# A change to a kernel

A Trainium2 kernel in raw Bass. Each change is traced through the code before it is run; then its result is given, and at the end why.

## The inputs

From the reference program:

~~~python
D_MODEL = 1024
BATCH = 1
SEQ = 256
DEPTH = 2
N_MIXERS = 3
CHUNK = 128
Q_BLOCK = 128
NORM_EPS = 1e-6
MEM_TOKENS = 256
MEM_HEADS = 4
MEM_HEAD_DIM = 128
MEM_WIDTH = MEM_HEADS * MEM_HEAD_DIM
GM_GROUPS = 8
GM_GROUP_DIM = 128
GM_WIDTH = GM_GROUPS * GM_GROUP_DIM
MLA_HEADS = 8
MLA_NOPE = 128
MLA_ROPE = 64
MLA_V = 128
MLA_Q_LORA = 768
MLA_KV_LORA = 256
ROPE_THETA = 10000.0
ML_HEADS = 4
ML_DV = 256
ML_DK = 128
CONV_K = 4
FF_DENSE = 2816
N_EXPERTS = 8
TOP_K = 2
FF_EXPERT = 1792
kernel_name = 'hybrid_gmlp_mla_mlstm_memory_moe_trunk'
~~~

The reference program's inputs, by name, type and shape:

~~~text
x: float32 [1, 256, 1024]
mem: float32 [1, 256, 1024]
positions: int32 [1, 256]
attn_norm: float32 [2, 1024]
mem_norm: float32 [2, 1024]
w_mem_kv: float32 [2, 1024, 1024]
ffn_norm: float32 [2, 1024]
final_norm: float32 [1024]
gm_w_in: float32 [1, 1024, 2560]
gm_v_norm: float32 [1, 1024]
gm_w_s: float32 [1, 8, 128, 128]
gm_b_s: float32 [1, 8, 128]
gm_w_out: float32 [1, 1536, 1024]
mla_w_in: float32 [1, 1024, 1600]
mla_q_norm: float32 [1, 768]
mla_w_uq: float32 [1, 768, 1536]
mla_kv_norm: float32 [1, 256]
mla_w_ukv: float32 [1, 256, 2048]
mla_w_out: float32 [1, 1536, 1024]
ml_w_in: float32 [0, 1024, 3592]
ml_conv_w: float32 [0, 4, 1024]
ml_conv_b: float32 [0, 1024]
ml_gate_b: float32 [0, 8]
ml_h_norm: float32 [0, 1024]
ml_w_out: float32 [0, 1536, 1024]
ff_w_gate: float32 [1, 1024, 2816]
ff_w_up: float32 [1, 1024, 2816]
ff_w_down: float32 [1, 2816, 1024]
moe_w_router: float32 [1, 1024, 8]
moe_b_router: float32 [1, 8]
moe_w_gate: float32 [1, 8, 1024, 1792]
moe_w_up: float32 [1, 8, 1024, 1792]
moe_w_down: float32 [1, 8, 1792, 1024]
~~~

## The kernel

This version passes the check below. Parts that the changes do not touch are left out, as marked.

~~~python
import numpy as np
import concourse.bass as bass
from concourse import mybir
from contextlib import ExitStack
F32 = mybir.dt.float32
F32R = mybir.dt.float32r
I32 = mybir.dt.int32
ALU = mybir.AluOpType
ACT = mybir.ActivationFunctionType
AX = mybir.AxisListType
P = 128
D = 1024
SEQ = 256
NT = SEQ // P
KD = D // P
# ... lines 16 to 24 left out
FHALF = FF // 2
FB = FHALF // P
FCH = FHALF // 4
E = 8
FE = 1792
EB = FE // P
ECH = FE // 2
EN = ECH // 2
EPS = 1e-6
MEM_SCALE = float(P) ** -0.5
MLA_SCALE = float(QK) ** -0.5
NEG = -1e30
# ... lines 37 to 42 stand in the diff
RAW, SPLIT = 3, 2
def two_pi_parts():
    parts, rest = [], TWO_PI
# ... lines 46 to 51 left out
def build(nc, x, mem, positions, attn_norm, mem_norm, w_mem_kv, ffn_norm, final_norm,
# ... lines 53 to 59 left out
    def add(w, k0, k, c0, n):
# ... lines 61 to 76 left out
    U_FF = []
    for h in range(2):
        gu = [(add(ff_w_gate[0], 0, KD, h * FHALF + c * FCH, FCH),
# ... lines 80 to 93 left out
    U_MOE = len(units)
    MU = 12
# ... lines 96 to 99 left out
        first, n = {}, 0
# ... lines 101 to 104 left out
    A_OF = numbered(("q0", 2), ("gv0", 1), ("k0", 2), ("v0", 1), ("gv1", 1), ("gu", 2), ("mix", 2),
# ... lines 106 to 114 left out
    A_FF = [A_OF["ff0"], A_OF["ff1"]]
# ... lines 116 to 119 left out
    A_MOE = A_OF["experts"]
    T_OF = numbered(("x0", 4), ("mem0", 4), ("ws", 2), ("att0", 8), ("u", 4), ("fn0", 4),
# ... lines 122 to 127 left out
    T_FH = [T_OF["fh0"], T_OF["fh1"]]
    T_C, T_ROPE = T_OF["c"], T_OF["rope"]
    T_MOE = T_OF["experts"]
# ... lines 131 to 136 stand in the diff
    LAT_GROUPS = [(t, hs, n) for i in (0, 4)
                  for t, hs, n in ((0, tuple(range(i, i + 4)), P),
                                   (1, (i, i + 1), SEQ), (1, (i + 2, i + 3), SEQ))]
# ... lines 140 to 148 left out
    with ctx:
        def sb(name, shape, dt=F32):
            return ctx.enter_context(nc.sbuf_tensor(name, shape, dt))
        def sem(name):
            return ctx.enter_context(nc.semaphore(name))
# ... lines 154 to 158 left out
        sel = sb("sel", [P, NT * P], F32R)
        selT = sb("selT", [P, NT * P], F32R)
        h = sb("h", [P, NT, D])
        R1 = sb("R1", [P, 2048])
        R2 = sb("R2", [P, 2048])
        R3 = sb("R3", [P, 4096])
        GB1 = sb("GB1", [P, D])
        GB2 = sb("GB2", [P, D])
        krT = sb("krT", [P, 2, SEQ])
        kr = sb("kr", [P, 2, NT, P])
        kraw = sb("kraw", [P, NT, ROPE])
        ident = sb("ident", [P, P])
# ... lines 171 to 189 left out
        wr = sb("wr", [P, KD, E])
        br = sb("br", [P, E])
        prio = sb("prio", [P, E])
        rt = sb("rt", [P, 12, NT, E])
# ... lines 194 to 201 stand in the diff
        S = [ctx.enter_context(nc.psum_tensor(f"S{b}", [P, 512], F32)) for b in range(2)]
        raw_full = [sem(f"raw_full{i}") for i in range(RAW)]
        blocks_in = [sem(f"blocks_in{i}") for i in range(RAW)]
        hi_done = sem("hi_done")
        lo_done = sem("lo_done")
        used = sem("used")
        t_done, s_done = sem("t_done"), sem("s_done")
        mixed_done, route_mm, scat_done = sem("mixed_done"), sem("route_mm"), sem("scat_done")
        a_free = [sem(f"a_free{i}") for i in range(2)]
        t_free = [sem(f"t_free{i}") for i in range(2)]
        s_free = [sem(f"s_free{i}") for i in range(2)]
        x_in = [sem(f"x_in{i}") for i in range(2)]
        mem_in, ws_in = sem("mem_in"), sem("ws_in")
        gb1_first, gb2_first = sem("gb1_first"), sem("gb2_first")
        gb1_in, gb2_in = sem("gb1_in"), sem("gb2_in")
        gbs_in, rope_in, rout_in, mem2_in = sem("gbs_in"), sem("rope_in"), sem("rout_in"), sem("mem2_in")
        consts, ones_set, gain_spread = sem("consts"), sem("ones_set"), sem("gain_spread")
        ssum_done = sem("ssum_done")
        rstd_done = sem("rstd_done")
        pool_step = sem("pool_step")
        xn_done = sem("xn_done")
        vss_done, vrs_done, vn_done = sem("vss_done"), sem("vrs_done"), sem("vn_done")
        max_done = sem("max_done")
        exp_done = sem("exp_done")
        prob_done = sem("prob_done")
        rope_ang, rope_cs, rope_done = sem("rope_ang"), sem("rope_cs"), sem("rope_done")
# ... lines 228 to 235 stand in the diff
        dve_step = sem("dve_step")
        out_done = sem("out_done")
        block = ctx.enter_context(nc.Block())
        xTv = [a[:, :].rearrange("p (k s) -> p k s", s=SEQ) for a in xT]
        wkv = [a[:, 0:FB * SEQ].rearrange("p (k s) -> p k s", s=SEQ) for a in wk]
        xg = [a[:, 0:KD * P] for a in xT]
# ... lines 242 to 247 stand in the diff
        memt = R2[:, :].rearrange("p (t d) -> p t d", t=NT)
        gv = memt
        qn = R2[:, :].rearrange("p (h s) -> p h s", h=HEADS)
        xnT = R2[:, :].rearrange("p (k s) -> p k s", k=KD)
        fsilu = R2[:, 0:NT * FCH].rearrange("p (t n) -> p t n", t=NT)
# ... lines 253 to 257 left out
        lv = R3[:, 2048:4096].rearrange("p (t n) -> p t n", t=NT)
        fhid = R3[:, 0:NT * FHALF].rearrange("p (t n) -> p t n", t=NT)
        esilu = R3[:, 0:ECH]
        ehid = R3[:, ECH:2 * ECH]
        wsr = R3[:, 0:1024].rearrange("p (g s) -> p g s", g=NG)
# ... lines 263 to 268 stand in the diff
        junk, junk_v, junk_end = R3[:, 3072:4096], R3[:, 2048:3072], R1[:, D:2 * D]
        mem_heads = [Heads(MEM_GROUPS, S_MEM[i], T_OF[f"att{i}"], last, KD, mv)
                     for i, last in enumerate((T_OF["att0"] + 7, T_OF["att1 last"]))]
# ... lines 272 to 280 left out
        def _(sp):
            def load(u, src):
                k, n = shape_of(u)
                at = (u % RAW) * UNIT
                if u >= RAW:
                    sp.wait_ge(lo_done, 2 * (u - RAW) + 2)
                dst = raw[:, at:at + k * n]
                if u in (U_QR, *U_UQ):
                    dst = dst.rearrange("p (k h c) -> p k h c", k=k, h=src.shape[2])
                    for kk in range(k):
                        done = raw_full if kk == k - 1 else blocks_in
                        sp.dma_start(dst[:, kk], src[:, kk]).then_inc(done[u % RAW], 16)
# ... lines 293 to 295 left out
            sp.dma_start(GB2[0:1, :], attn_norm[0:1, :]).then_inc(gb2_first, 16)
            for half in range(2):
                cols = slice(half * 512, (half + 1) * 512)
                sp.dma_start(h[:, :, cols], x[0][:, cols].rearrange("(t p) d -> p t d", p=P)
                             ).then_inc(x_in[half], 16)
            for u in range(3):
                load(u, units[u][0])
# ... lines 303 to 310 stand in the diff
                    k, n = moe_shape[j]
                    if j < 8:
                        w = (moe_w_gate, moe_w_up)[j // 2 % 2]
                        k0, c0 = 4 * (j % 2), ECH * (j // 4)
                    else:
                        w, k0, c0 = moe_w_down, 7 * ((j - 8) // 2), 512 * (j % 2)
                    src = w[0, bass.ds(e, 1), k0 * P:(k0 + k) * P, c0:c0 + n]
                    at = (u % RAW) * UNIT
                    sp.wait_ge(lo_done, ve * (2 * MU) + 2 * (u - RAW) + 2)
# ... lines 320 to 325 stand in the diff
            rounds = sp.value_load(nround[0:1, 0:1], min_val=E, max_val=2 * E)
            with sp.If(rounds > E):
                with sp.Fori(0, E) as e:
                    expert_loads(e, e + E)
            for t in range(NT):
                sp.wait_ge(xn_done, XN_OF["final"] + t + 1)
                sp.dma_start(out[0, t * P:(t + 1) * P, :], xn[:, t]).then_inc(out_done, 16)
            sp.wait_ge(out_done, 16 * NT)
        @block.tensor
        def _(pe):
# ... lines 336 to 339 left out
            def t_job(j):
                if j >= 2:
                    pe.wait_ge(t_free[j % 2], 2 * (j // 2))
                return T[j % 2]
            def s_job(j):
                if j >= 2:
                    pe.wait_ge(s_free[j % 2], j // 2)
                return S[j % 2]
            def split_ready(u, kk, it=0):
                k, n = shape_of(u)
                half = k * n // 2
                if kk == 0:
                    pe.wait_ge(lo_done, it * (2 * MU) + 2 * u + 1)
                if kk * n <= half < (kk + 1) * n:
                    pe.wait_ge(lo_done, it * (2 * MU) + 2 * u + 2)
# ... lines 355 to 358 left out
            def project(u, pair, acts, k0=0, first=True, final=True, before=None):
# ... lines 360 to 368 left out
                last.then_inc(used, 1)
# ... lines 370 to 379 left out
            def heads_T(u, j, acts, late=(), between=None):
                bank = a_job(j)[0]
# ... lines 382 to 387 left out
            def transposes(j, blocks):
                bank = t_job(j)
# ... lines 390 to 400 left out
            def attend(a, g, scores):
                if g + 1 < a.n:
                    t, hs, n = a.groups[g + 1]
                    bank = s_job(a.s0 + g + 1)
# ... lines 405 to 410 left out
                if g >= 1:
                    t, hs, n = a.groups[g - 1]
                    transposed(a.t_prob(g - 1))
                    bank = t_job(a.t_out(g - 1))
# ... lines 415 to 442 left out
            def nothing():
# ... lines 444 to 511 left out
            for hf in range(2):
                gu_units, down_units = U_FF[hf]
                j0, tj = A_FF[hf], T_FH[hf]
# ... lines 515 to 631 left out
            last.then_inc(route_mm, 1)
            pair = a_job(A_RT + 1)
            pe.wait_ge(mask_done, 1)
            mask = rt[:, 0]
            nc.tensor.matmul(pair[0][:, 0:E], tris[:, :], mask[:, 0, :], start=True, stop=True)
            nc.tensor.matmul(pair[1][:, 0:E], ones[:, :], mask[:, 0, :], start=True, stop=False)
            nc.tensor.matmul(pair[1][:, 0:E], tris[:, :], mask[:, 1, :], start=False, stop=True)
# ... lines 639 to 648 stand in the diff
                        for src in (xs[1], xs[0]):
                            for t in range(NT):
                                last = nc.tensor.matmul(bank[:, i * P:(i + 1) * P],
                                                        src[:, t, d * P:(d + 1) * P],
# ... lines 653 to 671 stand in the diff
                                                start=n == 0, stop=n == 1)
                    last.then_inc(scat_done, 1)
            def hidden_expert(ve, units4, j, before_second):
                pe.wait_ge(a_free[j % 2], ve * 4 + 2 * (j // 2))
                for n, u in enumerate(units4):
                    if n:
                        before_second()
                    for kk in range(4):
                        split_ready(u, kk, ve)
                        k = 4 * n + kk
                        stat = [a[:, k * P:(k + 1) * P] for a in xg]
                        for b in range(2):
                            mov = (part(hi, u, kk, b * EN, EN), part(lo, u, kk, b * EN, EN))
                            last = three(A[j % 2][b][:, 0:EN], stat, mov, k == 0, k == 7)
                    last.then_inc(used, 1)
            def hidden_T_expert(ve, c, tj):
                j = A_MOE + 2 * c + 1
# ... lines 689 to 705 stand in the diff
                    last = three(bank[:, :], [a[:, k * P:(k + 1) * P] for a in hT],
                                 (part(hi, u, kk, 0, 512), part(lo, u, kk, 0, 512)), k == 0, k == EB - 1)
                last.then_inc(used, 1)
            pe.wait_ge(route_done, 1)
            rounds = pe.value_load(nround[0:1, 0:1], min_val=E, max_val=2 * E)
            t1 = T_MOE + 2
# ... lines 712 to 746 stand in the diff
                return nc.scalar.activation(out, in_, ACT.Copy)
            def split(u, it=0):
                act.wait_ge(raw_full[u % RAW], it * (16 * MU // RAW) + 16 * (u // RAW + 1))
                if u in (U_QR, *U_UQ):
                    act.wait_ge(blocks_in[u % RAW], 16 * (QL // P - 1))
                if u >= SPLIT:
                    act.wait_ge(used, it * MU + u - SPLIT + 1)
                for i in range(2):
                    act_copy(piece(hi, SPLIT, u, i), piece(raw, RAW, u, i)).then_inc(hi_done, 1)
# ... lines 756 to 761 left out
            def t_bank(j, n=4):
                act.wait_ge(t_done, j + 1)
                return T[j % 2][:, 0:n * P].rearrange("p (k s) -> p k s", k=n)
            def t_hi(j, out, n=4):
                act_copy(out, t_bank(j, n)).then_inc(t_free[j % 2], 1)
# ... lines 767 to 769 left out
            def two_heads(u, j, out):
                act.wait_ge(used, u + 1)
                act_copy(out, A[j % 2][0][:, :].rearrange("p (h s) -> p h s", h=2)
                         ).then_inc(a_free[j % 2], 2)
            def attend(a, g, scale_of):
                if g + 1 < a.n:
# ... lines 776 to 778 left out
                    if g >= 1:
                        act.wait_ge(t_done, a.t_prob(g - 1) + 1)
# ... lines 781 to 785 left out
                    last.then_inc(s_free[gg % 2], 1)
                if 0 <= g < a.n:
                    j = a.t_prob(g)
                    if g >= 2:
                        act.wait_ge(t_done, a.t_out(g - 2) + 1)
                    act_copy(PPT[:, g % 2, :].rearrange("p (k s) -> p k s", k=4), t_bank(j)
                             ).then_inc(t_free[j % 2], 2)
# ... lines 793 to 800 left out
            def scaled(n, t):
                return rstd[:, n, t:t + 1]
# ... lines 803 to 815 left out
            def gelu(u, j, dst, i):
                act.wait_ge(used, u + 1)
                for t in range(NT):
                    nc.scalar.activation(dst[:, t, i * 512:(i + 1) * 512], A[j % 2][t][:, :], ACT.Gelu,
                                         scale=scaled(N_X[0], t)).then_inc(a_free[j % 2], 1)
# ... lines 821 to 868 left out
            for hf in range(2):
                gu_units, down_units = U_FF[hf]
                j0, tj = A_FF[hf], T_FH[hf]
                def hidden_hi(i, b0, n):
                    for t in range(NT):
                        t_hi(tj + 2 * i + t, wkv[0][:, b0:b0 + n, t * P:(t + 1) * P], n)
                for c in range(4):
# ... lines 876 to 881 left out
                    for t in range(NT):
                        nc.scalar.activation(fsilu[:, t, :], A[j % 2][t][:, 0:FCH], ACT.Silu,
                                             scale=scaled(N_FN[0], t)).then_inc(a_free[j % 2], 1)
# ... lines 885 to 916 left out
            for i, (c0, n) in enumerate(C_CHUNKS):
                j = A_C + i
                act.wait_ge(used, U_C[i] + 1)
                if c0 + n > D:
                    nc.scalar.activation(kraw[:, 0, :], A[j % 2][0][:, D - c0:n], ACT.Copy,
                                         scale=scaled(N_X[1], 0))
                    n = D - c0
                nc.scalar.activation(lat[:, 0, c0:c0 + n], A[j % 2][0][:, 0:n], ACT.Copy,
                                     scale=scaled(N_X[1], 0)).then_inc(a_free[j % 2], 1)
# ... lines 926 to 942 left out
            for i in range(2):
                u, j = U_UQ[i], A_UQ + 1 + i
                attend(att, 2 * i, mem_scale(1))
                act.wait_ge(used, u + 1)
# ... lines 947 to 950 left out
            def keys_values(i):
                u, j = U_UKV[i], A_UKV + 2 * i
                act.wait_ge(used, u + 1)
# ... lines 954 to 956 left out
                act_copy(lv[:, 0, i * 512:(i + 1) * 512], A[j % 2][0][:, :]).then_inc(a_free[j % 2], 1)
            act.wait_ge(s_done, S_MEM[1] + 4)
            keys_values(0)
            for t in range(NT):
                act_copy(qrT[:, :, t * P:(t + 1) * P], t_bank(T_ROPE + t)
                         ).then_inc(t_free[(T_ROPE + t) % 2], 2)
            j = T_ROPE + 2
            act.wait_ge(t_done, j + 1)
            act_copy(krT[:, :, :].rearrange("p b s -> p (b s)"), T[j % 2][:, :]).then_inc(t_free[j % 2], 2)
# ... lines 966 to 977 left out
            def router_in(half):
                for t in range(NT):
                    j = T_FN[1] + 2 * half + t
                    act_copy(xnT[:, 4 * half:4 * half + 4, t * P:(t + 1) * P], t_bank(j)
                             ).then_inc(t_free[j % 2], 2)
            router_in(0)
            residual_in(A_OUT[1])
            square_sums(N_FN[1], h)
            router_in(1)
            act.wait_ge(rstd_done, N_FN[1] + 1)
# ... lines 988 to 1004 stand in the diff
                j = A_MOE + 2 * c - 1
                act.wait_ge(a_free[j % 2], ve * 4 + 2 * (j // 2 + 1))
                j = A_MOE + 2 * c
                for b in range(2):
                    nc.scalar.activation(esilu[:, b * EN:(b + 1) * EN], A[j % 2][b][:, 0:EN], ACT.Silu
                                         ).then_inc(a_free[j % 2], 1)
# ... lines 1011 to 1054 stand in the diff
                                     accum_out=ssum[:, N_FINAL, t:t + 1]).then_inc(ssum_done, 1)
        @block.vector
        def _(dve):
            steps = [0]
            def step(ins):
                steps[0] += 1
                ins.then_inc(dve_step, 1)
                dve.wait_ge(dve_step, steps[0])
            def split(u, it=0):
                for i in range(2):
                    dve.wait_ge(hi_done, it * (2 * MU) + 2 * u + i + 1)
# ... lines 1066 to 1068 left out
            def normalise(n, src, dst, gain):
                dve.wait_ge(rstd_done, n + 1)
                for t in range(NT):
                    nc.vector.scalar_tensor_tensor(dst[:, t, :], src[:, t, :], rstd[:, n, t:t + 1],
                                                   gain[:, :], ALU.mult, ALU.mult).then_inc(xn_done, 1)
            def times_gain(half, gain):
                cols = slice(half * 512, (half + 1) * 512)
                times_row(half, gain[:, cols])
            def times_row(half, row):
                cols = slice(half * 512, (half + 1) * 512)
# ... lines 1079 to 1085 left out
            def t_lo(j, out, hi_part, n=4):
                dve.wait_ge(t_free[j % 2], 2 * (j // 2) + 1)
                nc.vector.tensor_tensor(out, T[j % 2][:, 0:n * P].rearrange("p (k s) -> p k s", k=n),
                                        hi_part.bitcast(F32), ALU.subtract).then_inc(t_free[j % 2], 1)
# ... lines 1090 to 1093 left out
            def maxima(a, g, scale_of, causal):
                if g + 1 < a.n:
                    t, hs, n = a.groups[g + 1]
                    gg = a.s0 + g + 1
                    bank = S[gg % 2][:, :].rearrange("p (h s) -> p h s", h=len(hs))
# ... lines 1099 to 1256 left out
            for hf in range(2):
                gu_units, down_units = U_FF[hf]
                j0, tj = A_FF[hf], T_FH[hf]
                def hidden_lo(i, b0, n):
                    for t in range(NT):
                        hi_part, lo_part = [a[:, b0:b0 + n, t * P:(t + 1) * P] for a in wkv]
                        t_lo(tj + 2 * i + t, lo_part, hi_part, n)
# ... lines 1264 to 1351 left out
            for i in range(2):
# ... lines 1353 to 1358 left out
                dve.wait_ge(used, u + 1)
# ... lines 1360 to 1364 left out
            def keys_values(i):
                u, j = U_UKV[i], A_UKV + 2 * i
                dve.wait_ge(used, u + 1)
# ... lines 1368 to 1389 left out
            times_gain(0, GB1)
            split(c0 + 2)
# ... lines 1392 to 1399 stand in the diff
            j = A_RT
            dve.wait_ge(rstd_done, N_FN[1] + 1)
            dve.wait_ge(rout_in, 32)
            dve.wait_ge(route_mm, 1)
# ... lines 1404 to 1408 left out
            pr = prio[:, :].unsqueeze(1).to_broadcast([P, NT, E])
# ... lines 1410 to 1417 left out
            nc.vector.tensor_tensor(r1[:, 2, :], r1[:, 1, :], r1[:, 0, :], ALU.subtract).then_inc(rt_exp_in, 1)
            nc.vector.tensor_tensor(mask, oh1, oh2, ALU.add).then_inc(mask_done, 1)
            for t in range(NT):
                dve.wait_ge(xs_hi, t + 1)
                nc.vector.scalar_tensor_tensor(xs[1][:, t, :], xn[:, t, :], rstd[:, N_FN[1], t:t + 1],
                                               xs[0][:, t, :].bitcast(F32), ALU.mult, ALU.subtract
                                               ).then_inc(xs_done, 1)
# ... lines 1425 to 1466 stand in the diff
                                            ALU.mult).then_inc(a_free[ju % 2], 1)
# ... lines 1468 to 1523 stand in the diff
                                               GB2[:, :], ALU.mult, ALU.mult).then_inc(xn_done, 1)
        @block.gpsimd
        def _(pool):
            steps = [0]
            def step(ins):
                steps[0] += 1
                ins.then_inc(pool_step, 1)
                pool.wait_ge(pool_step, steps[0])
            def gain(dst, vector, done, n=D):
                pool.dma_start(dst, vector.partition_broadcast(P)).then_inc(done, 16)
            def inverse_rms(out, sums, n_values, done, cols):
                step(nc.gpsimd.tensor_scalar(out, sums, 1.0 / n_values, EPS, ALU.mult, ALU.add))
                nc.gpsimd.tensor_tensor(out, out, mhalf[:, 0:cols], ALU.pow).then_inc(done, 1)
# ... lines 1537 to 1547 left out
            step(nc.gpsimd.affine_select(out=tris[:, :], in_=tris[:, :], pattern=[[1, P]],
                                         compare_op=ALU.is_gt, fill=0.0, base=0, channel_multiplier=-1))
            step(nc.gpsimd.affine_select(out=cmask[:, :], in_=cmask[:, :], pattern=[[-1, P]],
                                         compare_op=ALU.is_ge, fill=NEG, base=0, channel_multiplier=1))
            nc.gpsimd.iota(prio[:, :], pattern=[[-1, E]], base=E, channel_multiplier=0,
# ... lines 1553 to 1558 stand in the diff
                           allow_slow_non_contiguous=True).then_inc(gbs_in, 16)
            pool.dma_start(posi[:, :], positions.rearrange("a (t p) -> p (a t)", p=P),
# ... lines 1561 to 1584 left out
            pool.wait_ge(t_done, T_ROPE + 2)
            gain(GB1[:, :], ffn_norm[1], gb1_in)
            pool.wait_ge(t_done, T_FN[1])
            gain(GB2[:, :], final_norm, gb2_in)
# ... lines 1589 to 1597 stand in the diff
INPUTS = ["x", "mem", "positions", "attn_norm", "mem_norm", "w_mem_kv", "ffn_norm", "final_norm",
          "gm_w_in", "gm_v_norm", "gm_w_s", "gm_b_s", "gm_w_out",
# ... lines 1600 to 1613 left out
    got = run_bass_kernel_spmd(nc, [arrays], core_ids=[0])
    return got.results[0]["out_0"]
~~~

## The check

Each version is built for the chip and then run in the instruction-level simulator with its race detector on. The run must end, and the outputs must be finite and agree with the reference within bounds. A version can fail by a data race, a semaphore race, a deadlock, NaN or inf, wrong values, a read of memory that it has not written, or a refusal by the build. The simulator fills memory that was never written with NaN and refuses most reads of bytes that still belong to an earlier tile.

## Change 1, to the kernel above

~~~diff
--- before.py
+++ after.py
@@ -37,6 +37,8 @@
 MAGIC = 12582912.0
 TWO_PI = 2 * np.pi
 CAT = KD + MH
+BLOCKS = 2 * E + 1
+PER_T, PER_S = 6, 2
 C_CHUNKS = ((0, 384), (384, 352), (736, 352))
 OUT_ROWS = (KD, 0, 4)
 UNIT = 3584
@@ -131,6 +133,10 @@
     S_MEM = [0, 4]
     S_LAT = 8
     S_MOE = 14
+    xg_rows = nc.dram_tensor("xg_rows", (BLOCKS, P, D), F32, kind="Internal").ap()
+    y_rows = nc.dram_tensor("y_rows", (BLOCKS, P, D), F32, kind="Internal").ap()
+    xg_flat = xg_rows.rearrange("b p d -> (b p) d")
+    y_flat = y_rows.rearrange("b p d -> (b p) d")
     XN_OF = numbered(("x0", 4), ("mem0", 2), ("fn0", 4), ("mem1", 2), ("x1", 4), ("fn1", 4), ("final", NT))
     N_MEM, N_X, N_FN, N_CQ, N_CKV, N_FINAL = (0, 3), (1, 4), (2, 7), 5, 6, 8
     MEM_GROUPS = [(t, (2 * i, 2 * i + 1), SEQ) for t in range(NT) for i in range(2)]
@@ -194,8 +200,13 @@
         r1 = sb("r1", [P, 10, NT])
         rsm = sb("rsm", [P, NT * 32])
         nround = sb("nround", [P, 1], I32)
-        slot_of = sb("slot_of", [P, NT, 2 * E + 1])
-        gate_of = sb("gate_of", [P, NT, 2 * E + 1])
+        slot_of = sb("slot_of", [P, NT, E])
+        slot_last = sb("slot_last", [P, NT])
+        gate_last = sb("gate_last", [P, NT])
+        gate_row = sb("gate_row", [P, 2, NT])
+        rowf = sb("rowf", [P, 3, 2, NT])
+        row_to = sb("row_to", [P, 2, NT], I32)
+        row_from = sb("row_from", [P, 2, NT], I32)
         A = [[ctx.enter_context(nc.psum_tensor(f"A{p}{t}", [P, 512], F32)) for t in range(2)]
              for p in range(2)]
         T = [ctx.enter_context(nc.psum_tensor(f"T{b}", [P, 512], F32)) for b in range(2)]
@@ -228,8 +239,12 @@
         kr_copied = sem("kr_copied")
         c_ready = sem("c_ready")
         rt_exp_in, rt_exp = sem("rt_exp_in"), sem("rt_exp")
-        mask_done, route_done, moe_const = sem("mask_done"), sem("route_done"), sem("moe_const")
-        sel_done = sem("sel_done")
+        mask_done, route_done = sem("mask_done"), sem("route_done")
+        sel_done, sel_turned, selT_set = sem("sel_done"), sem("sel_turned"), sem("selT_set")
+        zero_set, zero_in, row_to_set, row_from_set = (sem("zero_set"), sem("zero_in"), sem("row_to_set"),
+                                                       sem("row_from_set"))
+        rows_ready, xg_in, xrow_in = sem("rows_ready"), sem("xg_in"), sem("xrow_in")
+        y_stored, y_back = sem("y_stored"), sem("y_back")
         y_hi = sem("y_hi")
         xs_hi, xs_done = sem("xs_hi"), sem("xs_done")
         act_step = sem("act_step")
@@ -242,6 +257,7 @@
         hT = [a[:, KD * P:KD * P + EB * P] for a in xT]
         xs = [a[:, 0:NT * D].rearrange("p (t d) -> p t d", t=NT) for a in wk]
         ys = [a[:, NT * D:NT * D + D] for a in wk]
+        xrow, yrow = R1[:, 0:D], R1[:, D:2 * D]
         xn = R1[:, :].rearrange("p (t d) -> p t d", t=NT)
         gu = xn
         lat = xn
@@ -263,6 +279,9 @@
         PP = R1[:, 0:1024].rearrange("p (a b) -> p a b", a=2)
         PPT = R1[:, 1024:2048].rearrange("p (a b) -> p a b", a=2)
         iota = R3[:, 3072:3072 + P]
+        sel_end = kr[:, 0].rearrange("p t s -> p (t s)")
+        rows_n = R2[:, :].rearrange("p (t d) -> p t d", t=NT)
+        y_from = [[R2[:, 0:D], R2[:, D:2 * D]], [R3[:, 2 * ECH:2 * ECH + D], GB1[:, :]]]
         qr = GB1[:, :].rearrange("p (t h r) -> p t h r", t=NT, h=HEADS)
         qrT = GB2[:, :].rearrange("p (i s) -> p i s", i=4)
         tmp = R3[:, 3072:4096].rearrange("p (i t h r) -> p i t h r", i=4, t=NT, h=4)
@@ -303,8 +322,15 @@
             sp.dma_start(memt, mem[0].rearrange("(t p) d -> p t d", p=P)).then_inc(mem_in, 16)
             sp.dma_start(GB1[:, :], mem_norm[0].partition_broadcast(P)).then_inc(gb1_first, 16)
             sp.dma_start(wsr, gm_w_s[0].rearrange("g t s -> t g s")).then_inc(ws_in, 16)
+            clear_after = [u for gu, dn in U_FF for u in (*[v for pair in gu for v in pair], *dn)][:BLOCKS]
             for u in range(3, U_MOE):
                 load(u, units[u][0])
+                if u in clear_after:
+                    b = clear_after.index(u)
+                    sp.wait_ge(zero_set, 1)
+                    sp.dma_start(xg_rows[b].rearrange("p (a c) -> p a c", c=NT * P),
+                                 sel[:, :].bitcast(F32).unsqueeze(1).to_broadcast([P, D // (NT * P), NT * P])
+                                 ).then_inc(zero_in if b else y_stored, 16)
             def expert_loads(e, ve):
                 for j in range(MU):
                     u = U_MOE + j
@@ -320,6 +346,16 @@
                     sp.dma_start(raw[:, at:at + k * n].rearrange("p (k n) -> p k n", n=n),
                                  src.rearrange("e (k p) n -> p (e k) n", p=P)
                                  ).then_inc(raw_full[u % RAW], 16)
+                    if j == 5:
+                        for b in range(2):
+                            sp.wait_ge(s_free[b], ve + S_MOE // 2 + 1)
+                        sp.dma_start(y_rows[bass.ds(ve, 1)].rearrange("b p d -> p (b d)"), yrow
+                                     ).then_inc(y_stored, 16)
+                    if j == 9:
+                        sp.wait_ge(xg_in, 16 * 2 * NT)
+                        sp.wait_ge(t_done, ve * PER_T + T_MOE + 2)
+                        sp.dma_start(xrow, xg_rows[bass.ds(ve + 1, 1)].rearrange("b p d -> p (b d)")
+                                     ).then_inc(xrow_in, 16)
             with sp.Fori(0, E) as e:
                 expert_loads(e, e)
             sp.wait_ge(route_done, 1)
@@ -639,10 +675,9 @@
             nc.tensor.matmul(pair[0][:, E:2 * E], ones[:, :], mask[:, 0, :], start=True, stop=False)
             nc.tensor.matmul(pair[0][:, E:2 * E], ones[:, :], mask[:, 1, :], start=False,
                              stop=True).then_inc(route_mm, 1)
-            def gather(tj, it):
+            def gather(tj):
                 for b in range(2):
-                    pe.wait_ge(t_free[(tj + b) % 2], it * 8 + 2 * ((tj + b) // 2))
-                    bank = T[(tj + b) % 2]
+                    bank = t_job(tj + b)
                     for i in range(4):
                         d = 4 * b + i
                         n = 0
@@ -653,19 +688,27 @@
                                                         sel[:, t * P:(t + 1) * P], start=n == 0, stop=n == 3)
                                 n += 1
                     last.then_inc(t_done, 1)
-            pe.wait_ge(moe_const, 1)
-            for c in range(2):
-                pe.wait_ge(s_free[(S_MOE + c) % 2], (S_MOE + c) // 2)
-                last = nc.tensor.matmul(S[(S_MOE + c) % 2][:, :], selT[:, 0:P], ys[0][:, c * 512:(c + 1) * 512],
-                                        start=True, stop=True)
-            last.then_inc(scat_done, 1)
+            def turn_rows(tj, ve):
+                pe.wait_ge(xrow_in, ve * 16 + 16)
+                for b in range(2):
+                    j = tj + b
+                    pe.wait_ge(t_free[j % 2], ve * PER_T + 2 * (j // 2))
+                    for i in range(4):
+                        last = nc.tensor.transpose(T[j % 2][:, i * P:(i + 1) * P],
+                                                   xrow[:, (4 * b + i) * P:(4 * b + i + 1) * P], ident[:, :])
+                    last.then_inc(t_done, 1)
             pe.wait_ge(xs_done, NT)
             pe.wait_ge(sel_done, 1)
-            gather(T_MOE, 0)
-            def scatter(t, ve):
+            gather(T_MOE)
+            pe.wait_ge(sel_done, 2)
+            bank = s_job(S_MOE)
+            for t in range(NT):
+                last = nc.tensor.transpose(bank[:, t * P:(t + 1) * P], sel_end[:, t * P:(t + 1) * P], ident[:, :])
+            last.then_inc(sel_turned, 1)
+            def scatter(t):
                 for c in range(2):
                     s = S_MOE + 2 + 2 * t + c
-                    pe.wait_ge(s_free[s % 2], ve * 3 + s // 2)
+                    pe.wait_ge(s_free[s % 2], rounds * (PER_S // 2) + s // 2)
                     for n in range(2):
                         last = nc.tensor.matmul(S[s % 2][:, :], selT[:, t * P:(t + 1) * P],
                                                 ys[1 - n][:, c * 512:(c + 1) * 512],
@@ -689,17 +732,17 @@
                 pe.wait_ge(a_free[j % 2], ve * 4 + 2 * (j // 2 + 1))
                 for n, nb_ in enumerate((4, 3)):
                     j = tj + n
-                    pe.wait_ge(t_free[j % 2], ve * 8 + 2 * (j // 2))
+                    pe.wait_ge(t_free[j % 2], ve * PER_T + 2 * (j // 2))
                     for b in range(nb_):
                         at = (4 * n + b) * P
                         last = nc.tensor.transpose(T[j % 2][:, b * P:(b + 1) * P], ehid[:, at:at + P],
                                                    ident[:, :])
                     last.then_inc(t_done, 1)
             def down(ve, u, c, half):
-                bank = S[(S_MOE + 6 + c) % 2]
+                s = S_MOE + 2 + c
+                bank = S[s % 2]
                 if half == 0:
-                    s = S_MOE + 6 + c
-                    pe.wait_ge(s_free[s % 2], ve * 3 + s // 2)
+                    pe.wait_ge(s_free[s % 2], ve * (PER_S // 2) + s // 2)
                 for kk in range(7):
                     split_ready(u, kk, ve)
                     k = 7 * half + kk
@@ -712,35 +755,29 @@
             with pe.Fori(0, rounds) as ve:
                 U = U_MOE
                 def gathered(b):
-                    pe.wait_ge(t_free[(T_MOE + b) % 2], ve * 8 + 2 * ((T_MOE + b) // 2 + 1))
+                    pe.wait_ge(t_free[(T_MOE + b) % 2], ve * PER_T + 2 * ((T_MOE + b) // 2 + 1))
+                def emptied_T(j):
+                    pe.wait_ge(t_free[j % 2], ve * PER_T + 2 * (j // 2 + 1))
                 gathered(0)
                 hidden_expert(ve, (U, U + 1), A_MOE, lambda: gathered(1))
-                scatter(0, ve)
-                def second_scatter():
-                    scatter(1, ve)
-                    for t in range(NT):
-                        j = t1 + t
-                        pe.wait_ge(t_free[j % 2], ve * 8 + 2 * (j // 2))
-                        nc.tensor.transpose(T[j % 2][:, 0:P], sel[:, t * P:(t + 1) * P].bitcast(F32),
-                                            ident[:, :]).then_inc(t_done, 1)
-                hidden_expert(ve, (U + 2, U + 3), A_MOE + 1, second_scatter)
+                hidden_expert(ve, (U + 2, U + 3), A_MOE + 1, nothing)
                 hidden_expert(ve, (U + 4, U + 5), A_MOE + 2, nothing)
-                hidden_T_expert(ve, 0, t1 + 2)
+                hidden_T_expert(ve, 0, t1)
                 hidden_expert(ve, (U + 6, U + 7), A_MOE + 3, nothing)
-                for j in (t1 + 2, t1 + 3):
-                    pe.wait_ge(t_free[j % 2], ve * 8 + 2 * (j // 2 + 1))
+                emptied_T(t1)
+                emptied_T(t1 + 1)
                 down(ve, U + 8, 0, 0)
-                hidden_T_expert(ve, 1, t1 + 4)
+                hidden_T_expert(ve, 1, t1 + 2)
                 down(ve, U + 9, 1, 0)
-                for j in (t1 + 4, t1 + 5):
-                    pe.wait_ge(t_free[j % 2], ve * 8 + 2 * (j // 2 + 1))
+                emptied_T(t1 + 2)
+                emptied_T(t1 + 3)
                 down(ve, U + 10, 0, 1)
-                pe.wait_ge(sel_done, ve + 2)
                 with pe.If(ve < rounds - 1):
-                    gather(t1 + 6, ve)
+                    turn_rows(t1 + 4, ve)
                 down(ve, U + 11, 1, 1)
-            scatter(0, rounds)
-            scatter(1, rounds)
+            pe.wait_ge(selT_set, 1)
+            scatter(0)
+            scatter(1)
         @block.scalar
         def _(act):
             def act_copy(out, in_):
@@ -988,17 +1025,26 @@
             for t in range(NT):
                 nc.scalar.activation(xs[0][:, t, :], xn[:, t, :], ACT.Copy, scale=scaled(N_FN[1], t)
                                      ).then_inc(xs_hi, 1)
+            act.wait_ge(route_mm, 1)
+            for t in range(NT):
+                nc.scalar.activation(rows_n[:, t, :], xn[:, t, :], ACT.Copy, scale=scaled(N_FN[1], t)
+                                     ).then_inc(rows_ready, 1)
             act.wait_ge(rt_exp_in, 1)
             nc.scalar.activation(r1[:, 3, :], r1[:, 2, :], ACT.Exp).then_inc(rt_exp, 1)
             split(c1 + 2)
             def gathered_hi(tj, it):
                 for b in range(2):
                     j = tj + b
-                    act.wait_ge(t_done, it * 8 + j + 1)
+                    act.wait_ge(t_done, it * PER_T + j + 1)
                     act_copy(xg[0][:, b * 512:(b + 1) * 512], T[j % 2][:, :]).then_inc(t_free[j % 2], 1)
-            def output_hi(c, it):
-                act.wait_ge(used, it * MU + U_MOE - 1 + c)
-                act.wait_ge(scat_done, 1)
+            def output_rows(c, ve):
+                act.wait_ge(used, ve * MU + U_MOE - 1 + c)
+                if c == 0:
+                    act.wait_ge(y_stored, ve * 16 + 16)
+                act_copy(yrow[:, c * 512:(c + 1) * 512], S[(S_MOE + c) % 2][:, :]
+                         ).then_inc(s_free[(S_MOE + c) % 2], 1)
+            def output_hi(c):
+                act.wait_ge(used, rounds * MU + U_MOE - 1 + c)
                 act_copy(ys[0][:, c * 512:(c + 1) * 512], S[(S_MOE + c) % 2][:, :]).then_inc(y_hi, 1)
             def silu(c, ve):
                 act.wait_ge(used, ve * MU + U_MOE + 4 * c + 2)
@@ -1011,44 +1057,43 @@
             def hidden_hi(c, tj, ve):
                 for n, blocks in enumerate((4, 3)):
                     j, at = tj + n, (7 * c + 4 * n) * P
-                    act.wait_ge(t_done, ve * 8 + j + 1)
+                    act.wait_ge(t_done, ve * PER_T + j + 1)
                     act_copy(hT[0][:, at:at + blocks * P], T[j % 2][:, 0:blocks * P]
                              ).then_inc(t_free[j % 2], 1)
             gathered_hi(T_MOE, 0)
+            act.wait_ge(rows_ready, NT)
+            act.wait_ge(sel_turned, 1)
+            act_copy(selT[:, :], S[S_MOE % 2][:, 0:NT * P]).then_inc(selT_set, 1)
             act.wait_ge(route_done, 1)
             rounds = act.value_load(nround[0:1, 0:1], min_val=E, max_val=2 * E)
             U, t1 = U_MOE, T_MOE + 2
             with act.Fori(0, rounds) as ve:
-                output_hi(0, ve)
-                output_hi(1, ve)
+                output_rows(0, ve)
+                output_rows(1, ve)
                 split(U + 2, ve)
                 split(U + 3, ve)
                 silu(0, ve)
                 split(U + 4, ve)
-                for t in range(NT):
-                    j = t1 + t
-                    act.wait_ge(t_done, ve * 8 + j + 1)
-                    act_copy(selT[:, t * P:(t + 1) * P], T[j % 2][:, 0:P]).then_inc(t_free[j % 2], 2)
                 split(U + 5, ve)
                 split(U + 6, ve)
                 split(U + 7, ve)
                 silu(1, ve)
-                hidden_hi(0, t1 + 2, ve)
+                hidden_hi(0, t1, ve)
                 split(U + 8, ve)
                 split(U + 9, ve)
-                hidden_hi(1, t1 + 4, ve)
+                hidden_hi(1, t1 + 2, ve)
                 split(U + 10, ve)
                 split(U + 11, ve)
                 with act.If(ve < rounds - 1):
-                    gathered_hi(t1 + 6, ve)
+                    gathered_hi(t1 + 4, ve)
                     split(U, ve + 1)
                     split(U + 1, ve + 1)
-            output_hi(0, rounds)
-            output_hi(1, rounds)
+            output_hi(0)
+            output_hi(1)
             for t in range(NT):
                 for c in range(2):
                     s = S_MOE + 2 + 2 * t + c
-                    act.wait_ge(s_free[s % 2], rounds * 3 + s // 2 + 1)
+                    act.wait_ge(s_free[s % 2], rounds * (PER_S // 2) + s // 2 + 1)
                 if t:
                     act.wait_ge(ssum_done, 2 * N_FINAL + 1)
                 nc.scalar.activation(junk_end, h[:, t, :], ACT.Square,
@@ -1392,8 +1437,6 @@
             add_residual(A_OUT[1] + 1, 512, 512, c1)
             added(A_OUT[1] + 1)
             times_gain(1, GB1)
-            step(nc.vector.memset(gate_of[:, :, :], 0.0))
-            step(nc.vector.memset(slot_of[:, :, :], -1.0))
             def bc(a):
                 return a.unsqueeze(2).to_broadcast([P, NT, E])
             mask, lg, eq, oh1, oh2, g = (rt[:, i] for i in range(6))
@@ -1425,42 +1468,42 @@
             j = A_RT + 1
             dve.wait_ge(route_mm, 2)
             for t in range(NT):
-                step(nc.vector.scalar_tensor_tensor(slot_of[:, t, 0:E], A[j % 2][t][:, 0:E], 1e4,
+                step(nc.vector.scalar_tensor_tensor(slot_of[:, t, :], A[j % 2][t][:, 0:E], 1e4,
                                                     mask[:, t, :], ALU.add, ALU.mult))
             nc.vector.tensor_reduce(r1[:, 7, 0:1], A[j % 2][0][:, E:2 * E], AX.X, ALU.max
                                     ).then_inc(a_free[j % 2], 2)
             dve.wait_ge(a_free[j % 2], 2 * (j // 2 + 1))
-            step(nc.vector.tensor_scalar(slot_of[:, :, E:2 * E], slot_of[:, :, 0:E], -1e4 - P, None, ALU.add))
-            step(nc.vector.tensor_scalar(slot_of[:, :, 0:E], slot_of[:, :, 0:E], -1e4, None, ALU.add))
-            def one_hot(ve):
-                for t in range(NT):
-                    last = nc.vector.tensor_scalar(sel[:, t * P:(t + 1) * P], iota,
-                                                   slot_of[:, t, bass.ds(ve, 1)], None, ALU.is_equal)
+            step(nc.vector.tensor_scalar(slot_of[:, :, :], slot_of[:, :, :], -1e4, None, ALU.add))
+            def one_hot(dst, slots):
+                for t in range(NT):
+                    last = nc.vector.tensor_scalar(dst[:, t * P:(t + 1) * P], iota, slots(t), None, ALU.is_equal)
                 last.then_inc(sel_done, 1)
             def gathered_lo(tj, it):
                 for b in range(2):
                     j, cols = tj + b, slice(b * 512, (b + 1) * 512)
-                    dve.wait_ge(t_free[j % 2], it * 8 + 2 * (j // 2) + 1)
+                    dve.wait_ge(t_free[j % 2], it * PER_T + 2 * (j // 2) + 1)
                     nc.vector.tensor_tensor(xg[1][:, cols], T[j % 2][:, :], xg[0][:, cols].bitcast(F32),
                                             ALU.subtract).then_inc(t_free[j % 2], 1)
-            def output_lo(c, it):
-                dve.wait_ge(y_hi, it * 2 + c + 1)
+            def output_lo(c):
+                dve.wait_ge(y_hi, c + 1)
                 cols = slice(c * 512, (c + 1) * 512)
                 nc.vector.tensor_tensor(ys[1][:, cols], S[(S_MOE + c) % 2][:, :], ys[0][:, cols].bitcast(F32),
                                         ALU.subtract).then_inc(s_free[(S_MOE + c) % 2], 1)
-            def add_outputs(t, ve):
+            def add_rows(k, t):
+                step(nc.vector.scalar_tensor_tensor(h[:, t, :], y_from[k][t], gate_row[:, k, t:t + 1],
+                                                    h[:, t, :], ALU.mult, ALU.add))
+            def add_outputs(t):
                 for c in range(2):
                     s = S_MOE + 2 + 2 * t + c
-                    dve.wait_ge(scat_done, ve * 4 + 2 * t + c + 2)
+                    dve.wait_ge(scat_done, 2 * t + c + 1)
                     cols = slice(c * 512, (c + 1) * 512)
-                    nc.vector.scalar_tensor_tensor(h[:, t, cols], S[s % 2][:, :],
-                                                   gate_of[:, t, bass.ds(ve, 1)], h[:, t, cols],
-                                                   ALU.mult, ALU.add).then_inc(s_free[s % 2], 1)
+                    nc.vector.scalar_tensor_tensor(h[:, t, cols], S[s % 2][:, :], gate_last[:, t:t + 1],
+                                                   h[:, t, cols], ALU.mult, ALU.add).then_inc(s_free[s % 2], 1)
             def multiply(c, ve, t_before):
                 jg, ju = A_MOE + 2 * c, A_MOE + 2 * c + 1
                 dve.wait_ge(used, ve * MU + U_MOE + 4 * c + 4)
                 dve.wait_ge(a_free[jg % 2], ve * 4 + 2 * (jg // 2 + 1))
-                dve.wait_ge(t_done, ve * 8 + t_before)
+                dve.wait_ge(t_done, ve * PER_T + t_before)
                 for b in range(2):
                     cols = slice(b * EN, (b + 1) * EN)
                     nc.vector.tensor_tensor(ehid[:, cols], A[ju % 2][b][:, 0:EN], esilu[:, cols],
@@ -1468,56 +1511,70 @@
             def hidden_lo(c, tj, ve):
                 for n, blocks in enumerate((4, 3)):
                     j, at = tj + n, (7 * c + 4 * n) * P
-                    dve.wait_ge(t_free[j % 2], ve * 8 + 2 * (j // 2) + 1)
+                    dve.wait_ge(t_free[j % 2], ve * PER_T + 2 * (j // 2) + 1)
                     nc.vector.tensor_tensor(hT[1][:, at:at + blocks * P], T[j % 2][:, 0:blocks * P],
                                             hT[0][:, at:at + blocks * P].bitcast(F32), ALU.subtract
                                             ).then_inc(t_free[j % 2], 1)
             dve.wait_ge(consts, 2)
-            one_hot(0)
+            one_hot(sel, lambda t: slot_of[:, t, 0:1])
             step(nc.vector.tensor_scalar(r1[:, 7, 1:2], r1[:, 7, 0:1], P + 0.5, float(E), ALU.is_gt, ALU.mult))
             nc.vector.tensor_scalar(nround[:, :], r1[:, 7, 1:2], float(E), None, ALU.add).then_inc(route_done, 1)
+            step(nc.vector.tensor_scalar(r1[:, 8, 0:1], r1[:, 7, 1:2], -float(P) / E, None, ALU.mult))
+            step(nc.vector.tensor_scalar(slot_last[:, :], slot_of[:, :, E - 1], r1[:, 8, 0:1], None, ALU.add))
+            dve.wait_ge(t_done, T_ROPE + 3)
+            one_hot(sel_end, lambda t: slot_last[:, t:t + 1])
             dve.wait_ge(rt_exp, 1)
             step(nc.vector.tensor_scalar(r1[:, 4, :], r1[:, 3, :], 1.0, None, ALU.add))
             step(nc.vector.reciprocal(r1[:, 5, :], r1[:, 4, :]))
             step(nc.vector.tensor_tensor(r1[:, 6, :], r1[:, 3, :], r1[:, 5, :], ALU.mult))
-            step(nc.vector.tensor_tensor(oh1, oh1, bc(r1[:, 5, :]), ALU.mult))
-            step(nc.vector.tensor_tensor(oh2, oh2, bc(r1[:, 6, :]), ALU.mult))
-            for r in range(2):
-                step(nc.vector.tensor_tensor(gate_of[:, :, 1 + r * E:1 + (r + 1) * E], oh1, oh2, ALU.add))
             gathered_lo(T_MOE, 0)
             split(c1 + 2)
+            rowv, rowk = rt[:, 6], rt[:, 7:9]
+            step(nc.vector.tensor_scalar(rowv, slot_of[:, :, :], P - 0.5, float(P * (E - 1)), ALU.is_gt, ALU.mult))
+            step(nc.vector.tensor_tensor(rowv, rowv, slot_of[:, :, :], ALU.add))
+            step(nc.vector.scalar_tensor_tensor(rowv, pr, -float(P), rowv, ALU.mult, ALU.add))
+            for k, oh in enumerate((oh1, oh2)):
+                step(nc.vector.tensor_tensor(rowk[:, k], oh, rowv, ALU.mult))
+                step(nc.vector.tensor_reduce(rowf[:, 0, k], rowk[:, k], AX.X, ALU.add))
+            nc.vector.tensor_scalar(row_to[:, :, :], rowf[:, 0], float(P * E), None, ALU.add).then_inc(row_to_set, 1)
+            step(nc.vector.tensor_scalar(r1[:, 8, 1:2], r1[:, 7, 1:2], float(P), -float(P), ALU.mult, ALU.add))
+            step(nc.vector.tensor_scalar(rowf[:, 1], rowf[:, 0], r1[:, 8, 1:2], None, ALU.is_lt))
+            nc.vector.tensor_scalar(rowf[:, 2], rowf[:, 0], float(P * (E + 1)), None, ALU.add).then_inc(row_from_set, 1)
+            step(nc.vector.tensor_tensor(gate_row[:, :, :], rowf[:, 1], r1[:, 5:7, :], ALU.mult))
+            step(nc.vector.tensor_tensor(r1[:, 0, :], oh1[:, :, E - 1], r1[:, 5, :], ALU.mult))
+            step(nc.vector.tensor_tensor(r1[:, 1, :], oh2[:, :, E - 1], r1[:, 6, :], ALU.mult))
+            step(nc.vector.tensor_tensor(gate_last[:, :], r1[:, 0, :], r1[:, 1, :], ALU.add))
             rounds = dve.value_load(nround[0:1, 0:1], min_val=E, max_val=2 * E)
             U, t1 = U_MOE, T_MOE + 2
             with dve.Fori(0, rounds) as ve:
-                output_lo(0, ve)
-                output_lo(1, ve)
                 split(U + 2, ve)
-                add_outputs(0, ve)
                 split(U + 3, ve)
-                add_outputs(1, ve)
                 split(U + 4, ve)
                 multiply(0, ve, t1)
                 split(U + 5, ve)
-                dve.wait_ge(t_done, ve * 8 + t1 + 2)
-                one_hot(ve + 1)
                 split(U + 6, ve)
                 split(U + 7, ve)
-                hidden_lo(0, t1 + 2, ve)
+                hidden_lo(0, t1, ve)
                 split(U + 8, ve)
-                multiply(1, ve, t1 + 4)
+                multiply(1, ve, t1 + 2)
                 split(U + 9, ve)
-                hidden_lo(1, t1 + 4, ve)
+                hidden_lo(1, t1 + 2, ve)
                 split(U + 10, ve)
                 split(U + 11, ve)
                 with dve.If(ve < rounds - 1):
-                    gathered_lo(t1 + 6, ve)
+                    gathered_lo(t1 + 4, ve)
                     split(U, ve + 1)
                     split(U + 1, ve + 1)
-            output_lo(0, rounds)
-            output_lo(1, rounds)
-            add_outputs(0, rounds)
-            add_outputs(1, rounds)
+            dve.wait_ge(y_back, 16 * 2 * NT)
+            for k in range(2):
+                for t in range(NT):
+                    add_rows(k, t)
+            output_lo(0)
+            output_lo(1)
+            add_outputs(0)
+            add_outputs(1)
             dve.wait_ge(gb2_in, 48)
+            dve.wait_ge(xrow_in, rounds * 16)
             for t in range(NT):
                 dve.wait_ge(rstd_done, N_FINAL + t + 1)
                 nc.vector.scalar_tensor_tensor(xn[:, t, :], h[:, t, :], rstd[:, N_FINAL, t:t + 1],
@@ -1553,6 +1610,7 @@
                            allow_small_or_imprecise_dtypes=True).then_inc(consts, 1)
             norm(N_MEM[0])
             norm(N_X[0])
+            nc.gpsimd.memset(sel[:, :].bitcast(F32), 0.0).then_inc(zero_set, 1)
             pool.wait_ge(xn_done, XN_OF["mem0"])
             gain(GB2[:, :], ffn_norm[0], gb2_in)
             pool.dma_start(gbs[:, :], gm_b_s[0].rearrange("g t -> t g"),
@@ -1589,9 +1647,25 @@
             norm(N_FN[1])
             nc.gpsimd.iota(iota, pattern=[[1, P]], base=0, channel_multiplier=0,
                            allow_small_or_imprecise_dtypes=True).then_inc(consts, 1)
-            for a in (selT[:, :], ys[0], ys[1]):
-                last = nc.gpsimd.memset(a.bitcast(F32), 0.0)
-            last.then_inc(moe_const, 1)
+            pool.wait_ge(zero_in, 16 * (BLOCKS - 1))
+            pool.wait_ge(y_stored, 16)
+            pool.wait_ge(rows_ready, NT)
+            pool.wait_ge(row_to_set, 1)
+            for k in range(2):
+                for t in range(NT):
+                    pool.indirect_dma_start(xg_flat, bass.IndirectOffsetOnAxis(row_to[:, k, t:t + 1], 0),
+                                            rows_n[:, t, :], None).then_inc(xg_in, 16)
+            pool.wait_ge(row_from_set, 1)
+            pool.wait_ge(route_done, 1)
+            rounds = pool.value_load(nround[0:1, 0:1], min_val=E, max_val=2 * E)
+            pool.wait_ge(xg_in, 16 * 2 * NT)
+            pool.wait_ge(y_stored, rounds * 16 + 16)
+            step(nc.gpsimd.tensor_tensor(row_from[:, :, :], rowf[:, 2], rowf[:, 1], ALU.mult))
+            for k in range(2):
+                for t in range(NT):
+                    pool.indirect_dma_start(y_from[k][t], None, y_flat,
+                                            bass.IndirectOffsetOnAxis(row_from[:, k, t:t + 1], 0)
+                                            ).then_inc(y_back, 16)
             for t in range(NT):
                 pool.wait_ge(ssum_done, 2 * N_FINAL + t + 1)
                 inverse_rms(rstd[:, N_FINAL, t:t + 1], ssum[:, N_FINAL, t:t + 1], D, rstd_done, 1)
~~~

### Trace

1. The hunks in order.
 - Constants: `BLOCKS` 17, `PER_T` 6, `PER_S` 2.
 - DRAM scratch `xg_rows`, `y_rows`, each 17 x 128 x 1024.
 - SBUF: `slot_of` shrinks; `slot_last`, `gate_last`, `gate_row`, `rowf`, `row_to`, `row_from` appear; `gate_of` goes.
 - Semaphores: `moe_const` goes; `zero_set`, `zero_in`, `rows_ready`, `xg_in`, `xrow_in`, `y_stored`, `y_back`, `sel_turned`, `selT_set` and others appear.
 - Views: `xrow`/`yrow` on R1, `sel_end` on kr, `rows_n` on R2, `y_from` on R2, R3, GB1.
 - SP: 17 clears sourced from `sel`; a y store at j=5; an x load at j=9.
 - PE: `turn_rows` replaces the in-loop gather, and scatter happens only after the loop.
 - ACT: `rows_n`, `output_rows`, one `selT` copy.
 - DVE: row arithmetic, `add_rows`, in-loop scatter adds removed.
 - Pool: memset of `sel`, four indirect scatters, four indirect gathers.

2. S-bank counts. Jobs 0 to 13 leave each `s_free` at 7. The transposes of `sel_end` take job 14 on S[0], wait 7. `output_rows(0, 0)` and `(1, 0)` raise each count to 8. `down` waits `ve * 1 + s // 2` with s = 16, 17, so 8 at ve=0, 9 at ve=1 and 8 + ve in general. After the loop the count is 7 + rounds; `output_lo` makes it 8 + rounds, what `scatter(0)` needs; `add_outputs(0)` gives 9 + rounds for `scatter(1)`. The final ACT waits are met. This closes.

3. T-bank counts. Each trip has two jobs each for `t1`, `t1 + 2` and `t1 + 4`, three per bank, two frees each: 6. `gathered(b)` at ve=1 needs 6 + 2*((T_MOE + b)//2 + 1), reached by the frees of trip 0's turned rows. `t_done` also rises 6 per trip. In the last trip PE, ACT and DVE all skip under `ve < rounds - 1`, and no later wait needs those counts.

4. Is the y store racing with `yrow`? SP waits both `s_free[b]` at ve + 8, that is, both ACT copies. ACT's next copy waits `y_stored` at `ve * 16 + 16`; at ve=0 the 16 comes from clear b=0, at ve=1 the 32 needs store 0. Only one is in flight at a time. At ve=0 S[0] holds the transposes plus older scores and S[1] old scores, so block 0 receives finite junk that is used only with gate 0.

5. Is the x load racing with xn or `xrow`? SP waits `xg_in` 64 and `t_done` at `ve * 6 + T_MOE + 2`. At ve=0 that follows PE's `xs_done` wait, and `xg_in` follows `rows_ready`. At ve=1 it follows trip 0's `turn_rows`. The last trip loads block `rounds`, at most 16 of 17, and `dve.wait_ge(xrow_in, rounds * 16)` covers it before xn is rewritten.

6. Row numbers. With `prio` = 8 - e, `rowv` = slot + 128e - 1024, plus 896 when slot is at least 128. `row_to` adds 1024: slot 5 of expert 2 gives 261; slot 130 of expert 0 gives 1026, block 8 row 2. `row_from` adds 1152, one block later, as round ve - 1 is stored in block ve. The last block is excluded by `is_lt` against -128 (8 rounds) or 896 (16 rounds), and `sel_end` covers exactly that block through `slot_last`. Destinations are distinct, meeting the Trainium skill's DMA rule on repeated scatter indices.

7. Are rows read before they exist? Clears: `clear_after` takes 17 FF units; the gate/up units alone are 16 and the down units add more, so 17 exist. The 16 clears after b=0 give `zero_in` 256, and pool waits that and `y_stored` 16 before scattering. Gathers wait `y_stored` at `rounds * 16 + 16`, and read blocks 0 to rounds - 1 only. `add_rows` waits `y_back` 64.

8. R2 reuse: `rows_n` overwrites `xnT` after `route_mm` 1, the router matmuls' increment. The gathers into R2 follow `xg_in`. `sel_end` waits `t_done` at T_ROPE + 3, past the kr transposes. `selT` is copied after `sel_turned` and read after `selT_set`. These close.

9. `sel` itself now has a new set of readers. Pool runs `nc.gpsimd.memset(sel[:, :].bitcast(F32), 0.0).then_inc(zero_set, 1)`, and SP issues 17 DMAs whose source is `sel[:, :].bitcast(F32)...`, completing on `zero_in` (b=1 to 16) and `y_stored` (b=0). DVE later runs `one_hot(sel, lambda t: slot_of[:, t, 0:1])`, a write over all of `sel`. What makes that write wait for the DMA reads?
 - The line before it is `dve.wait_ge(consts, 2)`. Pool raises `consts` at the iota, which stands before `pool.wait_ge(zero_in, 16 * (BLOCKS - 1))`.
 - `zero_in` is new, so no left-out unchanged line can wait on it; its only waiter is pool. Pool's signals after that wait are `xg_in` and later, and pool also needs `row_to_set`, which DVE raises after `one_hot(sel)`. No edge can return in time.
 - `y_stored` is waited by ACT in `output_rows` and by pool, both too late for this write.

10. Does a later weight load cover it? DVE has by then consumed units that SP loaded after the clears, through `raw_full` and `hi_done`. The Trainium skill on DMA says a later descriptor's completion on one queue of one SDMA engine implies that an earlier one finished reading. That is a physical argument, engine by engine, favouring unharmed values if the loads use the same rings. The same page names the completion semaphore as the ordering a kernel author has. By semaphore edges, the reads on `zero_in` and the DVE write of `sel` stay unordered.

11. Deadlock check. SP at j=5 needs ACT's `output_rows`, which needs `used` at U_MOE and `route_done`, both independent of later loads. SP at j=9 needs the scatters, fed by DVE work before its loop. PE's turn needs only that load. No cycle appears. SBUF growth is small and replaces `gate_of`.

12. Counters, row arithmetic and buffer reuse hold. The exposed place is the write of `sel` by `one_hot(sel, ...)` against the clearing DMAs that read it, with `zero_in` waited only by pool and too late. The values would probably survive, as the clears run long before, so the fault would show as a reported race and not as wrong numbers. The doubt is whether same-queue read order is credited by the detector; if it is, the version passes. A data race is the forecast, by a narrow margin.

Verdict before the run: it fails with a data race (chance of passing: 46 in 100).

### Result

The version was refused by the build.

~~~text
AssertionError: tensor_tensor on nc.gpsimd: an integer mult needs in0, in1 and out of one dtype, got dt.float32, dt.float32 and dt.int32 (neuron-cc: NCC_EBIR028 "Integer TensorTensor operation mult requires matching dtypes for all operands"); convert first, or use nc.vector.tensor_tensor
  line 1687, in kernel: build(nc, *args, out)
  line 1582, in build: @block.gpsimd
  line 1663, in _: step(nc.gpsimd.tensor_tensor(row_from[:, :, :], rowf[:, 2], rowf[:, 1], ALU.mult))
~~~

## Trying a fix

The message refuses one call, at line 1663: `nc.gpsimd.tensor_tensor` with `ALU.mult`, whose inputs are `dt.float32` and whose output is `dt.int32`. The inputs are `rowf[:, 2]` and `rowf[:, 1]`, cut from `rowf`, which `sb` makes F32 by default; the output `row_from` is declared I32. Change 1 added both the tensors and the product. The rule counts the integer output as an integer multiply and then wants three equal dtypes. The kernel wants a float product, turned into an integer row number only on the write. A repair can supply that on an engine allowed to convert, and must finish before the gathers read `row_from`. The Vector stream makes both factors, so it can also form the product and raise `row_from_set` after it. `row_to` and `nround` are already written by Vector `tensor_scalar` operations. No other printed Pool `tensor_tensor` writes an integer tensor from floats.

~~~diff
--- before.py
+++ after.py
@@ -1540,5 +1540,6 @@
             step(nc.vector.tensor_scalar(r1[:, 8, 1:2], r1[:, 7, 1:2], float(P), -float(P), ALU.mult, ALU.add))
             step(nc.vector.tensor_scalar(rowf[:, 1], rowf[:, 0], r1[:, 8, 1:2], None, ALU.is_lt))
-            nc.vector.tensor_scalar(rowf[:, 2], rowf[:, 0], float(P * (E + 1)), None, ALU.add).then_inc(row_from_set, 1)
+            step(nc.vector.tensor_scalar(rowf[:, 2], rowf[:, 0], float(P * (E + 1)), None, ALU.add))
+            nc.vector.tensor_tensor(row_from[:, :, :], rowf[:, 2], rowf[:, 1], ALU.mult).then_inc(row_from_set, 1)
             step(nc.vector.tensor_tensor(gate_row[:, :, :], rowf[:, 1], r1[:, 5:7, :], ALU.mult))
             step(nc.vector.tensor_tensor(r1[:, 0, :], oh1[:, :, E - 1], r1[:, 5, :], ALU.mult))
@@ -1661,5 +1662,4 @@
             pool.wait_ge(xg_in, 16 * 2 * NT)
             pool.wait_ge(y_stored, rounds * 16 + 16)
-            step(nc.gpsimd.tensor_tensor(row_from[:, :, :], rowf[:, 2], rowf[:, 1], ALU.mult))
             for k in range(2):
                 for t in range(NT):
~~~

The product moves to the engine that the message names; `step` orders `rowf[:, 2]` before it, and `row_from_set` now covers `row_from`, which Pool waits for before its gathers. The row numbers are small whole numbers, exact in fp32. Both step counters follow their own lists, so no count moves apart. The refusal came before any run, so the race doubted at `one_hot(sel, ...)` or another refusal at the new indirect DMAs may still show. That is the main risk. Chance of passing: 62 in 100.

The patched version passed the check.

The pass confirms that the build accepts the product on the Vector engine, and that the doubted write of `sel` and the new indirect DMAs draw no complaint; the patched version was not run on a chip. The patch cures the fault. It gives up Pool's part in the row arithmetic and adds one `step` wait to the Vector stream, a wait that the product needs for its input `rowf[:, 2]`.

## Why change 1 failed

The rule comes from the message: a `tensor_tensor` multiply on `nc.gpsimd` that writes an integer tensor takes no mixed dtypes, so a conversion has to come first or the operation has to go to `nc.vector`. Before the change no integer row numbers were formed: `gate_of` and `slot_of` were filled by Vector operations, and the integer `nround` was written by a Vector `tensor_scalar`. No program exists from the refused version.

The trace in hindsight. No step checked the operands of the new Pool multiply. Step 6 worked out the values of `row_from`, and step 8 placed the gathers, but neither compared the declared dtypes of the factors and the product.

Steps 9, 10 and 12 turned the clears' reads of `sel` against `one_hot(sel, ...)` into the forecast. The patched version touches none of those lines, and no race was reported for it. Step 10 already held the argument: later weight loads follow on the same SP queue, and within one ring a later packet's write comes after an earlier packet's read. The clears have 128 partitions outermost, and so, as printed, do the expert loads; by the Trainium skill's DMA page such a transfer spreads over 16 engines. The loads that DVE has consumed by then, through `hi_done`, are likely of the same shape, though part of `load` is left out. Where the rings are the same, the waits on `raw_full` and `hi_done` carry that order to the DVE write, so the unordered pair that steps 10 and 12 conclude from `zero_in` alone does not follow; which ordering the detector credits is not known.

Step 11 also misjudged the SBUF change: the printed tiles fall from 68 words per partition (`slot_of` and `gate_of`, 34 each) to 44, so there is no growth.

To carry over. When a change adds a `nc.gpsimd.tensor_tensor` multiply that writes an integer tensor, read the declared dtype of both inputs and the output before tracing its values. A float-to-int conversion has to come first, such as by a Vector copy, if the multiply stays on Pool and itself writes the integer tensor; otherwise the multiply can move to the Vector engine.
